# A change to a kernel

A Trainium2 kernel in Tile for eight cores. Each change is traced through the code before it is run; then its result is given, and at the end why.

## The inputs

From the reference program:

~~~python
D_MODEL = 2048
BATCH = 1
SEQ = 256
DEPTH = 1
CHUNK = 64
D_MIX = D_MODEL
D_LRU = D_MIX // 2
N_LRU_HEADS = 8
LRU_HEAD_DIM = D_LRU // N_LRU_HEADS
D_SC = D_MIX - D_LRU
N_SC_GROUPS = 16
SC_GROUP_DIM = D_SC // N_SC_GROUPS
LRU_CONV_W = 4
SC_CONV_W = 3
RG_C = 8.0
D_FF = 5632
EPS = 1e-6
D_IN = 2 * D_LRU + 3 * D_SC
kernel_name = "hybrid_rglru_shortconv_macaron_block"
_drawn_inputs = setup_float32
def setup_float32(seed: int = 0) -> dict:
    key = jax.random.key(0)
    ks = jax.random.split(key, 32)
    f32 = jnp.float32
    def nrm(k, shape, fan_in):
        return jax.random.normal(k, shape, f32) * (fan_in ** -0.5)
    def gain(k, shape):
        return 1.0 + 0.05 * jax.random.normal(k, shape, f32)
    L = DEPTH
    u = jax.random.uniform(ks[20], (L, D_LRU), f32, 0.9, 0.999)
    a0 = u ** (1.0 / RG_C)
    lam = jnp.log(a0) - jnp.log1p(-a0)
    return {
        "x": jax.random.normal(ks[0], (BATCH, SEQ, D_MODEL), f32),
        "ffn1_pre_g": gain(ks[1], (L, D_MODEL)),
        "ffn1_w_gate": nrm(ks[2], (L, D_MODEL, D_FF), D_MODEL),
        "ffn1_w_up": nrm(ks[3], (L, D_MODEL, D_FF), D_MODEL),
        "ffn1_w_down": nrm(ks[4], (L, D_FF, D_MODEL), D_FF),
        "ffn1_post_g": gain(ks[5], (L, D_MODEL)),
        "mix_pre_g": gain(ks[6], (L, D_MODEL)),
        "w_in": nrm(ks[7], (L, D_MODEL, D_IN), D_MODEL),
        "lru_conv_w": nrm(ks[8], (L, LRU_CONV_W, D_LRU), LRU_CONV_W),
        "lru_conv_b": 0.01 * jax.random.normal(ks[9], (L, D_LRU), f32),
        "lru_w_r": nrm(ks[10], (L, N_LRU_HEADS, LRU_HEAD_DIM, LRU_HEAD_DIM), LRU_HEAD_DIM),
        "lru_b_r": 0.01 * jax.random.normal(ks[11], (L, N_LRU_HEADS, LRU_HEAD_DIM), f32),
        "lru_w_i": nrm(ks[12], (L, N_LRU_HEADS, LRU_HEAD_DIM, LRU_HEAD_DIM), LRU_HEAD_DIM),
        "lru_b_i": 0.01 * jax.random.normal(ks[13], (L, N_LRU_HEADS, LRU_HEAD_DIM), f32),
        "lru_lambda": lam,
        "sc_conv_w": nrm(ks[14], (L, SC_CONV_W, D_SC), SC_CONV_W),
        "w_out": nrm(ks[15], (L, D_MIX, D_MODEL), D_MIX),
        "mix_post_g": gain(ks[16], (L, D_MODEL)),
        "ffn2_pre_g": gain(ks[17], (L, D_MODEL)),
        "ffn2_w_gate": nrm(ks[18], (L, D_MODEL, D_FF), D_MODEL),
        "ffn2_w_up": nrm(ks[19], (L, D_MODEL, D_FF), D_MODEL),
        "ffn2_w_down": nrm(ks[21], (L, D_FF, D_MODEL), D_FF),
        "ffn2_post_g": gain(ks[22], (L, D_MODEL)),
    }
def setup_float32(seed=0):
    import zlib
    import numpy as np
    out = dict(_drawn_inputs(seed))
    spreads = {}
    factors = {'lru_conv_b': 3.309, 'lru_b_r': 64.0, 'lru_b_i': 52.549, 'ffn2_post_g': 3.577}
    for name, (base, spread) in spreads.items():
        noise = np.random.default_rng([zlib.crc32(name.encode()), seed]).standard_normal(out[name].shape)
        drawn = base * np.exp(spread * noise) if base else spread * noise
        out[name] = __import__('jax').numpy.asarray(drawn.astype(out[name].dtype))
    for name, factor in factors.items():
        out[name] = (out[name] * factor).astype(out[name].dtype)
    return out
def setup_inputs():
    return {k: jnp.asarray(v).astype(jnp.bfloat16) for k, v in setup_float32(0).items()}
~~~

## The kernel

This version passes the check below.

~~~python
import concourse.tile as tile
import concourse.bass as bass
from concourse import mybir
from concourse.masks import make_identity
BF = mybir.dt.bfloat16
F32 = mybir.dt.float32
I32 = mybir.dt.int32
AX = ("core_a", "core_b", "hbm")
A = mybir.ActivationFunctionType
ALU = mybir.AluOpType
EPS = 1e-6
D = 2048
def input_shard_spec():
    spec = {}
    for f in ("ffn1", "ffn2"):
        spec[f + "_w_gate"] = (None, None, AX)
        spec[f + "_w_up"] = (None, None, AX)
        spec[f + "_w_down"] = (None, AX, None)
    spec["lru_conv_w"] = (None, None, AX)
    spec["lru_conv_b"] = (None, AX)
    spec["lru_w_r"] = (None, AX, None, None)
    spec["lru_w_i"] = (None, AX, None, None)
    spec["lru_b_r"] = (None, AX, None)
    spec["lru_b_i"] = (None, AX, None)
    spec["lru_lambda"] = (None, AX)
    spec["sc_conv_w"] = (None, None, AX)
    return spec
S = 0.41275518 ** 0.5
C1 = -1.32509287 / S
C0 = 1.91231805
MAGIC = 1597200000.0
def kernel(tc, ins, outs):
    nc = tc.nc
    pid = nc.partition_id()
    G = [list(range(8))]
    with (
        tc.sbuf_pool(name="w", bufs=1) as wp,
        tc.sbuf_pool(name="c", bufs=1) as cp,
        tc.sbuf_pool(name="s4", bufs=6) as sp4,
        tc.sbuf_pool(name="t", bufs=2) as tp,
        tc.sbuf_pool(name="big", bufs=1) as big,
        tc.psum_pool(name="ps", bufs=8) as pp,
    ):
        def bank(dtype=F32, n=512):
            return pp.tile([128, n], dtype, name="bank", tag="bank")
        def T(name, shape, dtype=F32):
            return tp.tile(shape, dtype, name=name)
        def rsqrt(x, out, name, n):
            y = T("rq_y" + name, [128, n])
            t = T("rq_t" + name, [128, n])
            nc.vector.tensor_scalar(y[:].bitcast(I32), x.bitcast(I32), -0.5, MAGIC, ALU.mult, ALU.add)
            nc.vector.scalar_tensor_tensor(t[:], y[:], S, y[:], ALU.mult, ALU.mult)
            nc.vector.tensor_tensor(t[:], t[:], x, ALU.mult)
            nc.vector.scalar_tensor_tensor(t[:], t[:], C1, t[:], ALU.add, ALU.mult)
            nc.vector.scalar_tensor_tensor(out, t[:], C0, y[:], ALU.add, ALU.mult)
        onesb = cp.tile([128, 128], BF, name="onesb")
        nc.vector.memset(onesb[:], 1.0)
        pre = cp.tile([128, 2], F32, name="pre")
        nc.scalar.activation(pre[:, 0:1], onesb[:, 0:1], A.Silu)
        warm = bank()
        for _ in range(20):
            nc.tensor.matmul(warm[:, 0:128], onesb[:], onesb[:], start=True, stop=True)
        xh = [sp4.tile([128, D], BF, name=f"xh{h}", tag="s4") for h in range(2)]
        xsrc = ins["x"][0]
        for h in range(2):
            for j in range(2):
                nc.sync.dma_start(out=xh[h][:, 1024 * j:1024 * j + 1024], in_=xsrc[128 * h:128 * h + 128, 1024 * j:1024 * j + 1024])
        grow = cp.tile([16, 128], BF, name="grow")
        nc.scalar.dma_start(out=grow[:], in_=ins["ffn1_pre_g"][0].rearrange("(a b) -> a b", b=128))
        idf = cp.tile([128, 128], F32, name="idf")
        make_identity(nc, idf[:])
        idb = cp.tile([128, 128], BF, name="idb")
        nc.vector.tensor_copy(idb[:], idf[:])
        prow_b = cp.tile([80, 128], BF, name="prow_b")
        nc.gpsimd.memset(prow_b[:], 0.0)
        q = nc.gpsimd
        for i, n in enumerate(("ffn1_post_g", "mix_pre_g", "mix_post_g", "ffn2_pre_g")):
            q.dma_start(out=prow_b[16 * i:16 * i + 16, :], in_=ins[n][0].rearrange("(a b) -> a b", b=128))
        q.dma_start(out=prow_b[64:68, :], in_=ins["lru_conv_w"][0])
        q.dma_start(out=prow_b[68:69, :], in_=ins["lru_conv_b"][:, :])
        q.dma_start(out=prow_b[69:70, :], in_=ins["lru_b_r"][0])
        q.dma_start(out=prow_b[70:71, :], in_=ins["lru_b_i"][0])
        q.dma_start(out=prow_b[71:72, :], in_=ins["lru_lambda"][:, :])
        q.dma_start(out=prow_b[72:75, :], in_=ins["sc_conv_w"][0])
        gprow = cp.tile([8, 256], BF, name="gprow")
        q.dma_start(out=gprow[:], in_=ins["ffn2_post_g"][0].rearrange("(c n) -> c n", n=256))
        flow = []
        def wdma(out, in_, depth):
            i = nc.sync.dma_start(out=out, in_=in_)
            if depth and len(flow) >= depth:
                tc.add_manual_dep(i.ins, flow[-depth].ins.name, mybir.DependencyInfo(mybir.DependencyClass.Sync, mybir.DependencyReason.DATA), reason="short DMA queue")
            flow.append(i)
        wgu = wp.tile([128, 16, 1408], BF, name="wgu")
        wdn = wp.tile([128, 6, D], BF, name="wdn")
        nc.gpsimd.memset(wdn[0:64, 0, :], 0.0)
        def load_gu(f, lo, hi, step, depth=None):
            g = ins[f + "_w_gate"][0].rearrange("(k p) n -> p k n", p=128)
            u = ins[f + "_w_up"][0].rearrange("(k p) n -> p k n", p=128)
            for k in range(lo, hi, step):
                wdma(wgu[:, k:k + step, 0:704], g[:, k:k + step, :], depth)
                wdma(wgu[:, k:k + step, 704:1408], u[:, k:k + step, :], depth)
        def load_dn(f, depth=None):
            s = ins[f + "_w_down"][0]
            wdma(wdn[64:128, 0, :], s[0:64, :], depth)
            m = s[64:704, :].rearrange("(k p) n -> p k n", p=128)
            for c in range(4):
                for a, b in ((0, 3), (3, 5)):
                    wdma(wdn[:, 1 + a:1 + b, 512 * c:512 * c + 512], m[:, a:b, 512 * c:512 * c + 512], depth)
        load_gu("ffn1", 0, 4, 1)
        xo = [sp4.tile([16, D], BF, name=f"xo{h}", tag="s4") for h in range(2)]
        for h in range(2):
            nc.sync.dma_start(out=xo[h][:], in_=xsrc[bass.ds(pid * 16 + 128 * h, 16), :])
        load_gu("ffn1", 4, 16, 1)
        load_dn("ffn1")
        win = cp.tile([128, 16, 5, 128], BF, name="win")
        wi = ins["w_in"][0].rearrange("(k p) (s n) -> p k s n", p=128, s=5)
        wri = cp.tile([128, 2, 128], BF, name="wri")
        nc.sync.dma_start(out=wri[:, 0, :], in_=ins["lru_w_r"][0, 0])
        nc.sync.dma_start(out=wri[:, 1, :], in_=ins["lru_w_i"][0, 0])
        for s in (0, 1, 3, 4, 2):
            for a, b in ((0, 6), (6, 11), (11, 16)):
                wdma(win[:, a:b, s, :], wi[:, a:b, s, bass.ds(pid * 128, 128)], 3)
        wout = cp.tile([128, 2, D], BF, name="wout")
        for c in range(2):
            for a in range(2):
                wdma(wout[:, a, 1024 * c:1024 * c + 1024], ins["w_out"][0][bass.ds(pid * 128 + 1024 * a, 128), 1024 * c:1024 * c + 1024], 3)
        sel = cp.tile([128, 16], BF, name="sel")
        with nc.allow_low_precision("0/1 matrix"):
            nc.vector.tensor_reduce(out=sel[:], in_=idf[:].rearrange("p (r t) -> p t r", r=8), axis=mybir.AxisListType.X, op=ALU.add)
        onesd = cp.tile([128, 128], BF, name="onesd")
        nc.gpsimd.memset(onesd[:], 1.0 / D)
        onesf = cp.tile([128, 128], F32, name="onesf")
        nc.gpsimd.memset(onesf[:], 1.0)
        epsm = cp.tile([128, 128], F32, name="epsm")
        nc.gpsimd.memset(epsm[:], EPS / 128)
        hids = [cp.tile([128, 6, 128], BF, name=f"hid{h}") for h in range(2)]
        for h in range(2):
            nc.gpsimd.memset(hids[h][0:64, 0, :], 0.0)
        rec = [cp.tile([128, D], BF, name=f"rec{h}") for h in range(2)]
        ev = [cp.tile([128, 8, 16, 16], BF, name=f"ev{h}") for h in range(2)]
        rbx = [cp.tile([128, 8, 16], F32, name=f"rbx{h}") for h in range(2)]
        recf = [t[:].rearrange("p (r n) -> p r n", r=8) for t in rec]
        evf = [t[:].rearrange("p r a t -> p r (a t)") for t in ev]
        shared = [t[:] for t in rec + ev + rbx]
        with tc.collective(replica_groups=G, shared_outs=shared, sems=36) as cc, tc.manual_schedule(engines={mybir.EngineType.PE, mybir.EngineType.Pool, mybir.EngineType.Activation}):
            sems = list(cc.sems)
            def bcast(dst, src, **kw):
                s = sems.pop(0)
                n = cc.remote_dma_broadcast_einops(dst, src, remote_sem=s, **kw)
                cc.wait_inc(s, n, acquire=[dst])
            def mm(out, l, r, st, sp_):
                nc.tensor.matmul(out, l, r, start=st, stop=sp_)
            g1pre = cp.tile([128, 16], F32, name="g1pre")
            uT0 = [cp.tile([128, 16, 128], BF, name=f"uT0{h}") for h in range(2)]
            hT = [cp.tile([128, 16, 16], F32, name=f"hT{h}") for h in range(2)]
            hg = [cp.tile([128, 16, 16], F32, name=f"hg{h}") for h in range(2)]
            pg_ = bank(BF, 1024)
            nc.tensor.transpose(pg_[:, 0:16], grow[:], idb[0:16, 0:16])
            nc.vector.tensor_copy(g1pre[:], pg_[:, 0:16])
            for h in range(2):
                db0 = 0
                for gi, n in enumerate((4, 3, 4, 2, 3)):
                    pt = bank(BF, 1024)
                    for i in range(n):
                        nc.tensor.transpose(pt[:, 128 * i:128 * i + 128], xh[h][:, 128 * (db0 + i):128 * (db0 + i) + 128], idb[:])
                    if gi % 2 == 0:
                        nc.vector.tensor_tensor(uT0[h][:, db0:db0 + n, :], pt[:, 0:128 * n].rearrange("p (a b) -> p a b", a=n), g1pre[:, db0:db0 + n].unsqueeze(2).to_broadcast([128, n, 128]), ALU.mult)
                    else:
                        for i in range(n):
                            nc.scalar.activation(uT0[h][:, db0 + i, :], pt[:, 128 * i:128 * i + 128], A.Copy, scale=g1pre[:, db0 + i:db0 + i + 1])
                    db0 += n
            rb0 = [cp.tile([128, 128], F32, name=f"rb0{h}") for h in range(2)]
            def x_rstd(h):
                junk = sp4.tile([128, D], BF, name="junk", tag="s4")
                ss = T("ss", [128, 2])
                rs = T("rs0", [128, 1])
                nc.scalar.activation(junk[:], xh[h][:], A.Square, accum_out=ss[:, 0:1])
                nc.vector.tensor_scalar(ss[:, 1:2], ss[:, 0:1], 1.0 / D, EPS, ALU.mult, ALU.add)
                rsqrt(ss[:, 1:2], rs[:], "1", 1)
                dg = T("dg", [128, 128])
                nc.vector.tensor_scalar(dg[:], idf[:], rs[:], None, ALU.mult)
                def f():
                    b = bank()
                    mm(b[:, 0:128], onesf[:], dg[:], True, True)
                    nc.vector.tensor_copy(rb0[h][:], b[:, 0:128])
                return f
            pT = cp.tile([128, 80], F32, name="pT")
            g1post, gmpre, gmpost, g2pre = [pT[:, 16 * i:16 * i + 16] for i in range(4)]
            sp = cp.tile([128, 8], F32, name="sp")
            c4, n4 = sp[:, 1:2], sp[:, 2:3]
            gpg = cp.tile([128, 2, 16], F32, name="gpg")
            dcw = cp.tile([128, 10, 128], BF, name="dcw")
            e16 = cp.tile([128, 16], F32, name="e16")
            bd = cp.tile([128, 128], F32, name="bd")
            rep = cp.tile([8, 16, 8], BF, name="rep")
            gpf = cp.tile([128, 256], F32, name="gpf")
            def params():
                pb = bank(BF, 1024)
                nc.tensor.transpose(pb[:, 0:80], prow_b[:], idb[0:80, 0:80])
                nc.vector.tensor_copy(pT[:], pb[:, 0:80])
                nc.vector.tensor_scalar(g1post, g1post, 0.5, None, ALU.mult)
                nc.vector.tensor_tensor(gpg[:, 0, :], g1post, gmpre, ALU.mult)
                nc.vector.tensor_tensor(gpg[:, 1, :], gmpost, g2pre, ALU.mult)
                nc.scalar.activation(sp[:, 0:1], pT[:, 71:72], A.Softplus, scale=-1.0)
                nc.scalar.activation(sp[:, 3:4], sp[:, 0:1], A.Silu)
                nc.vector.tensor_scalar(sp[:, 1:2], sp[:, 0:1], -4.0, None, ALU.mult)
                nc.vector.tensor_scalar(sp[:, 2:3], sp[:, 0:1], 4.0, None, ALU.mult)
                for j, col in enumerate((64, 65, 66, 67, 68, 69, 70, 72, 73, 74)):
                    nc.vector.tensor_scalar(dcw[:, j, :], idf[:], pT[:, col:col + 1], None, ALU.mult)
                nc.vector.tensor_reduce(out=e16[:], in_=idf[:].rearrange("p (t c) -> p t c", c=8), axis=mybir.AxisListType.X, op=ALU.add)
                nc.vector.tensor_scalar(bd[:].rearrange("p (t c) -> p t c", c=8), e16[:].unsqueeze(2).to_broadcast([128, 16, 8]), 1.0 / D, None, ALU.mult)
                nc.vector.tensor_copy(rep[:], idf[0:8, 0:8].unsqueeze(1).to_broadcast([8, 16, 8]))
                b = bank()
                mm(b[:, 0:256], rep[:].rearrange("k t c -> k (t c)"), gprow[:], True, True)
                nc.vector.tensor_scalar(gpf[:], b[:, 0:256], 0.5, None, ALU.mult)
            def res_x(h):
                px = bank()
                for db in range(16):
                    mm(px[:, 16 * db:16 * db + 16], xo[h][:, 128 * db:128 * db + 128], idb[0:16, 0:16], True, True)
                nc.vector.tensor_copy(hT[h][:], px[:, 0:256].rearrange("p (a b) -> p a b", a=16))
                nc.gpsimd.tensor_tensor(hg[h][:], hT[h][:], gmpre.unsqueeze(2).to_broadcast([128, 16, 16]), ALU.mult)
            class Mix:
                def __init__(self):
                    self.ev = []
                def add(self, t, fn):
                    self.ev.append((t, fn))
                    self.ev.sort(key=lambda e: e[0])
                def due(self):
                    while self.ev and self.ev[0][0] <= 0:
                        self.ev.pop(0)[1]()
                def run(self, fill):
                    for cost, fn in fill:
                        self.due()
                        fn()
                        self.ev = [(t - cost, f) for t, f in self.ev]
                def need(self, e, attr):
                    while not getattr(e, attr):
                        self.wait(max(0.0, self.ev[0][0]))
                def wait(self, dt):
                    self.ev = [(t - dt, f) for t, f in self.ev]
                    self.due()
                def flush(self):
                    while self.ev:
                        self.wait(self.ev[0][0])
            mix = Mix()
            def spin(n):
                b = bank()
                for _ in range(n):
                    mm(b[:, 0:128], onesb[:], onesb[:], True, True)
            class GU:
                def __init__(self, mov, rb, hid):
                    self.mov, self.rb, self.hid, self.b, self.k = mov, rb, hid, None, 0
                def one(self, i, k, first, last):
                    if self.b is None:
                        self.b = [bank() for _ in range(3)]
                    mm(self.b[i // 4][:, 128 * (i % 4):128 * (i % 4) + 128], wgu[:, k, 128 * i:128 * i + 128], self.mov(k), first, last)
                TAIL = 4
                def step(self):
                    k = self.k
                    if k < 16 - self.TAIL:
                        self.k += 1
                        mix.run([(0.066, lambda i=i: self.one(i, k, k == 0 and i % 4 == 0, False)) for i in range(11)])
                        return
                    self.k = 16
                    self.begin()
                    for i in range(11):
                        mix.run([(0.066, lambda k=k: self.one(i, k, False, k == 15 and i in (3, 7, 10))) for k in range(16 - self.TAIL, 16)])
                        if i in (3, 7, 10):
                            self.finish(i)
                def begin(self):
                    self.gm = big.tile([128, 6, 128], F32, name="gm")
                    self.sil = big.tile([128, 6, 128], F32, name="sil")
                def finish(self, i):
                    b = [x[:].rearrange("p (a n) -> p a n", a=4) for x in self.b]
                    gm, sil, hid = self.gm, self.sil, self.hid
                    rb = lambda n, lo=0: self.rb[lo:128].unsqueeze(1).to_broadcast([128 - lo, n, 128])
                    if i == 3:
                        nc.vector.tensor_tensor(gm[:, 0:4, :], b[0], rb(4), ALU.mult)
                        nc.scalar.activation(sil[64:128, 0:4, :], gm[0:64, 0:4, :], A.Silu)
                        nc.scalar.activation(sil[0:64, 1:5, :], gm[64:128, 0:4, :], A.Silu)
                    elif i == 7:
                        nc.vector.tensor_tensor(gm[:, 4:6, :], b[1][:, 0:2, :], rb(2), ALU.mult)
                        nc.vector.tensor_tensor(hid[64:128, 0, :], sil[64:128, 0, :], gm[64:128, 5, :], ALU.mult)
                        nc.scalar.activation(sil[64:128, 4:6, :], gm[0:64, 4:6, :], A.Silu)
                        nc.scalar.activation(sil[0:64, 5, :], gm[64:128, 4, :], A.Silu)
                        nc.vector.tensor_tensor(sil[:, 1:3, :], sil[:, 1:3, :], rb(2), ALU.mult)
                        nc.vector.tensor_tensor(hid[:, 1:3, :], sil[:, 1:3, :], b[1][:, 2:4, :], ALU.mult)
                        nc.vector.tensor_tensor(sil[:, 3:6, :], sil[:, 3:6, :], rb(3), ALU.mult)
                    else:
                        nc.vector.tensor_tensor(hid[:, 3:6, :], sil[:, 3:6, :], b[2][:, 0:3, :], ALU.mult)
            def down_block(c, lhs, w, part, after, split=False, act=(0, 1, 2, 3)):
                b = [None]
                n = len(lhs)
                def cols(v):
                    if split:
                        return v.rearrange("p (c n) -> p c n", n=256)[:, 4 * (c % 2):4 * (c % 2) + 4, 128 * (c // 2):128 * (c // 2) + 128]
                    return v[:, 512 * c:512 * c + 512]
                def ps(v):
                    return v.rearrange("p (c n) -> p c n", n=128) if split else v
                def f(i):
                    if i == 0:
                        b[0] = bank()
                    mm(ps(b[0][:]), lhs[i][0](), cols(w[:, lhs[i][1], :]), i == 0, i == n - 1)
                    if i == n - 1:
                        if c not in act:
                            nc.vector.tensor_copy(cols(part[:]), ps(b[0][:]))
                        else:
                            nc.scalar.copy(cols(part[:]), ps(b[0][:]))
                        after(c)
                mix.run([(0.263, lambda i=i: f(i)) for i in range(n)])
            def ffn_lhs(gu):
                return [((lambda k=k: gu.hid[:, k, :]), k) for k in range(6)]
            class Exchange:
                def __init__(self, s, gpost, gpre, gpg, offs):
                    self.offs = offs
                    self.s, self.h, self.gpost, self.gpre, self.gpg = s, s % 2, gpost, gpre, gpg
                    self.part = sp4.tile([128, D], BF, name="part", tag="s4")
                    self.red_b = None
                    self.sent_u = self.sent_r = False
                def piece(self, c):
                    h = self.h
                    bcast(rec[h][:, 512 * c:512 * c + 512], self.part[:, 512 * c:512 * c + 512], rearrange="R (S t) c -> S (R t) c")
                    if self.offs:
                        mix.add(self.offs[c // 3], lambda: self.red(c))
                def red(self, c):
                    h = self.h
                    if c == 0:
                        self.red_b = bank()
                    for i in range(4):
                        db = 4 * c + i
                        mm(self.red_b[:, 16 * db:16 * db + 16], rec[h][:, 128 * db:128 * db + 128], sel[:], True, True)
                    if c == 3:
                      with tc.high_priority():
                        r = self.red_b[:, 0:256]
                        r3 = r.rearrange("p (a t) -> p a t", a=16)
                        self.sq = T("sq", [128, 16, 16], BF)
                        nc.scalar.activation(self.sq[:].rearrange("p a t -> p (a t)"), r, A.Square)
                        self.rgg = T("rgg", [128, 16, 16])
                        nc.vector.tensor_tensor(self.rgg[:], r3, self.gpg.unsqueeze(2).to_broadcast([128, 16, 16]), ALU.mult)
                        self.rg = T("rg", [128, 16, 16])
                        nc.vector.tensor_tensor(self.rg[:], r3, self.gpost.unsqueeze(2).to_broadcast([128, 16, 16]), ALU.mult)
                        if self.offs:
                            mix.add(self.offs[2], self.stat1)
                def rstd(self, sq, out):
                    b = bank()
                    mm(b[:, 0:16], epsm[:], onesf[:, 0:16], True, False)
                    for a in range(16):
                        mm(b[:, 0:16], onesd[:], sq[:, a, :], False, a == 15)
                    rsqrt(b[:, 0:16], out, "16", 16)
                def stat1(self):
                    with tc.high_priority():
                        self.stat1_()
                    self.sent_u = True
                    if self.offs:
                        mix.add(self.offs[3], self.stat2)
                def stat1_(self):
                    h = self.h
                    rs = T("rs", [128, 16])
                    self.rstd(self.sq, rs[:])
                    us = T("us", [128, 16, 16], BF)
                    t = T("ut", [128, 16, 16])
                    for j in range(2):
                        sl = slice(8 * j, 8 * j + 8)
                        nc.vector.tensor_tensor(t[:, sl, :], self.rgg[:, sl, :], rs[:].unsqueeze(1).to_broadcast([128, 8, 16]), ALU.mult)
                        nc.vector.tensor_tensor(us[:, sl, :], t[:, sl, :], hg[h][:, sl, :], ALU.add)
                        bcast(ev[h][:, :, sl, :].rearrange("p r a t -> p r (a t)"), us[:, sl, :].rearrange("p a t -> p (a t)"), repeat="R p f -> S p R f")
                    t1 = T("t1", [128, 16, 16])
                    nc.vector.tensor_tensor(t1[:], self.rg[:], rs[:].unsqueeze(1).to_broadcast([128, 16, 16]), ALU.mult)
                    nc.vector.tensor_tensor(hT[h][:], t1[:], hT[h][:], ALU.add)
                    self.sq2 = T("sq2", [128, 16, 16], BF)
                    nc.scalar.activation(self.sq2[:], hT[h][:], A.Square)
                def stat2(self):
                    rs = T("rs2", [128, 16])
                    with tc.high_priority():
                        self.rstd(self.sq2, rs[:])
                        bcast(rbx[self.h][:], rs[:], repeat="R p f -> S p R f")
                    self.sent_r = True
                    if self.s < 2:
                        nc.vector.tensor_tensor(hg[self.h][:], hT[self.h][:], g2pre.unsqueeze(2).to_broadcast([128, 16, 16]), ALU.mult)
                    if self.s >= 2:
                        hrow_prep(self.h)
            hrow = [cp.tile([128, 2, 128], F32, name=f"hrow{h}") for h in range(2)]
            def hrow_prep(h):
                h2c = big.tile([128, 2, 16, 8], F32, name="h2c")
                for i in range(2):
                    nc.gpsimd.tensor_copy(h2c[:, i, :, :], hT[h][:].rearrange("p (c i) t -> p i t c", i=2)[:, i, :, :])
                def tr():
                    b = bank()
                    for i in range(2):
                        nc.tensor.transpose(b[:, 128 * i:128 * i + 128], h2c[:, i].rearrange("p t c -> p (t c)"), idf[:])
                    nc.vector.tensor_copy(hrow[h][:], b[:, 0:256].rearrange("p (j n) -> p j n", j=2))
                mix.add(6.0, tr)
            gu = [GU(lambda k, h=h: uT0[h][:, k, :], rb0[h][:], hids[h]) for h in range(2)]
            xr = [x_rstd(h) for h in range(2)]
            ex = [Exchange(0, g1post, gmpre, gpg[:, 0, :], (4.0, 3.5, 0.8, 3.2))]
            side = {3: params, 5: xr[0], 6: xr[1], 8: lambda: res_x(0), 9: lambda: res_x(1)}
            gu[0].step()
            for k in range(1, 13):
                gu[0].step()
                if 2 <= k < 12:
                    gu[1].step()
                if k in side:
                    side[k]()
            gu[1].step()
            gu[1].step()
            for c in range(3):
                down_block(c, ffn_lhs(gu[0]), wdn, ex[0].part, ex[0].piece)
            gu[1].step()
            down_block(3, ffn_lhs(gu[0]), wdn, ex[0].part, ex[0].piece)
            ex.append(Exchange(1, g1post, gmpre, gpg[:, 0, :], None))
            for c in range(4):
                down_block(c, ffn_lhs(gu[1]), wdn, ex[1].part, ex[1].piece)
                if c == 1:
                    nc.scalar.activation(sp[:, 4:5], ex[1].part[:, 0:1], A.Exp)
            load_gu("ffn2", 0, 16, 2, 2)
            xbuf = cp.tile([128, 4 + 256], BF, name="xbuf")
            vbuf = cp.tile([128, 2 + 256], BF, name="vbuf")
            hs = cp.tile([128, 256], F32, name="hs")
            nc.gpsimd.memset(xbuf[:, 0:3], 0.0)
            nc.gpsimd.memset(vbuf[:, 0:2], 0.0)
            class Mixer:
                def __init__(self, h):
                    self.h, self.o = h, 128 * h
                    self.y = T("y", [128, 2, 128], BF)
                    self.rb = rbx[h][:].rearrange("p r t -> p (r t)")
                def zin(self, s, out):
                    mix.run([(0.066, lambda k=k: mm(out, win[:, k, s, :], ev[self.h][:, :, k, :], k == 0, k == 15)) for k in range(16)])
                def x(self):
                    o = self.o
                    self.zx = bank()
                    mix.need(ex[self.h], "sent_u")
                    self.zin(0, self.zx[:, 0:128])
                    mix.need(ex[self.h], "sent_r")
                    nc.vector.tensor_tensor(xbuf[:, 3 + o:3 + o + 128], self.zx[:, 0:128], self.rb, ALU.mult)
                def gate(self):
                    self.zg = bank()
                    self.zin(1, self.zg[:, 0:128])
                    gz = T("gz", [128, 128])
                    q = T("gq", [128, 128])
                    nc.vector.tensor_tensor(gz[:], self.zg[:, 0:128], self.rb, ALU.mult)
                    nc.scalar.activation(q[:], gz[:], A.Square)
                    nc.vector.scalar_tensor_tensor(q[:], q[:], 1.0 / 0.044715, gz[:], ALU.add, ALU.mult)
                    nc.scalar.activation(q[:], q[:], A.Tanh, scale=0.7978845608028654 * 0.044715)
                    nc.vector.scalar_tensor_tensor(q[:], q[:], 1.0, gz[:], ALU.add, ALU.mult)
                    self.gelu = q
                def conv(self):
                    o = self.o
                    pc = self.zx[:, 128:256]
                    mm(pc, dcw[:, 4, :], onesb[:], True, False)
                    for k in range(4):
                        mm(pc, dcw[:, k, :], xbuf[:, o + k:o + k + 128], False, k == 3)
                    self.xc = T("xc", [128, 128], BF)
                    nc.vector.tensor_copy(self.xc[:], pc)
                def gates(self):
                    h, o = self.h, self.o
                    pg = bank()
                    for j in range(2):
                        mm(pg[:, 128 * j:128 * j + 128], dcw[:, 5 + j, :], onesb[:], j == 0, False)
                    for j in range(2):
                        mm(pg[:, 128 * j:128 * j + 128], wri[:, j, :], self.xc[:], False, j == 1)
                    tri = T("tri", [128, 2, 128])
                    nc.scalar.activation(tri[:].rearrange("p a b -> p (a b)"), pg[:, 0:256], A.Tanh, scale=0.5)
                    a = T("a", [128, 128])
                    a2 = T("a2", [128, 128])
                    th = T("th", [128, 128])
                    nc.scalar.activation(a[:], tri[:, 0, :], A.Exp, scale=c4, bias=c4)
                    nc.scalar.activation(th[:], tri[:, 0, :], A.Tanh, scale=n4, bias=n4)
                    nc.scalar.activation(a2[:], a[:], A.Square)
                    m2 = T("m2", [128, 128])
                    nc.vector.scalar_tensor_tensor(m2[:], a2[:], 1.0, th[:], ALU.add, ALU.mult)
                    bx = T("bx", [128, 128])
                    nc.vector.scalar_tensor_tensor(bx[:], tri[:, 1, :], 1.0, self.xc[:], ALU.add, ALU.mult)
                    rm = T("rm", [128, 128])
                    rsqrt(m2[:], rm[:], "128", 128)
                    nc.vector.tensor_tensor(bx[:], bx[:], m2[:], ALU.mult)
                    nc.vector.tensor_tensor(bx[:], bx[:], rm[:], ALU.mult)
                    init = 0.0 if h == 0 else hs[:, 127:128]
                    nc.vector.tensor_tensor_scan(hs[:, o:o + 128], a[:], bx[:], init, ALU.mult, ALU.add)
                    nc.vector.scalar_tensor_tensor(self.y[:, 0, :], self.gelu[:], 0.25, hs[:, o:o + 128], ALU.mult, ALU.mult)
                def c(self):
                    self.zc = bank()
                    self.zin(3, self.zc[:, 0:128])
                    rb2 = T("rb2", [128, 128])
                    nc.scalar.activation(rb2[:], self.rb, A.Square)
                    self.cs = T("cs", [128, 128])
                    nc.vector.tensor_tensor(self.cs[:], self.zc[:, 0:128], rb2[:], ALU.mult)
                def xx(self):
                    o = self.o
                    self.zin(4, self.zg[:, 128:256])
                    nc.vector.tensor_tensor(vbuf[:, 2 + o:2 + o + 128], self.zg[:, 128:256], self.cs[:], ALU.mult)
                def b(self):
                    self.zin(2, self.zc[:, 128:256])
                    self.bs = T("bs", [128, 128])
                    nc.vector.tensor_tensor(self.bs[:], self.zc[:, 128:256], self.rb, ALU.mult)
                def sc(self):
                    o = self.o
                    pv = self.zx[:, 256:384]
                    for k in range(3):
                        mm(pv, dcw[:, 7 + k, :], vbuf[:, o + k:o + k + 128], k == 0, k == 2)
                    nc.vector.tensor_tensor(self.y[:, 1, :], pv, self.bs[:], ALU.mult)
                def out(self, e):
                    lhs = [((lambda: self.y[:, 1, :]), 1), ((lambda: self.y[:, 0, :]), 0)]
                    for c in range(4):
                        down_block(c, lhs, wout, e.part, e.piece)
            m = [Mixer(0), Mixer(1)]
            mix.need(ex[0], "sent_r")
            m[0].x()
            ex[1].red(0)
            m[0].gate()
            ex[1].red(1)
            m[0].conv()
            ex[1].red(2)
            m[0].c()
            ex[1].red(3)
            m[0].gates()
            m[0].xx()
            ex[1].stat1()
            m[0].b()
            m[0].sc()
            spin(16)
            ex[1].stat2()
            m[1].x()
            m[1].gate()
            ex.append(Exchange(2, gmpost, g2pre, gpg[:, 1, :], None))
            m[0].out(ex[2])
            m[1].conv()
            m[1].c()
            m[1].gates()
            ex[2].red(0)
            ex[2].red(1)
            m[1].xx()
            ex[2].red(2)
            ex[2].red(3)
            m[1].b()
            ex[2].stat1()
            m[1].sc()
            spin(16)
            ex[2].stat2()
            ex.append(Exchange(3, gmpost, g2pre, gpg[:, 1, :], (4.0, 3.5, 0.8, 3.2)))
            m[1].out(ex[3])
            nc.scalar.activation(sp[:, 5:6], m[1].y[:, 0, 0:1], A.Silu)
            mix.need(ex[2], "sent_u")
            gu2 = [GU(lambda k, h=h: ev[h][:, :, k, :], rbx[h][:].rearrange("p r t -> p (r t)"), hids[h]) for h in range(2)]
            for k in range(12):
                gu2[0].step()
                if k == 6:
                    load_dn("ffn2", 3)
                if k >= 8:
                    mix.need(ex[3], "sent_u")
                    gu2[1].step()
            mix.need(ex[2], "sent_r")
            gu2[0].step()
            mix.need(ex[3], "sent_r")
            while gu2[1].k < 16:
                gu2[1].step()
            def final(h, part_):
                st = {}
                def red(j):
                    if j == 0:
                        st["b"] = bank()
                    b = st["b"]
                    for r in range(8):
                        mm(b[:, 128 * j:128 * j + 128], idb[:], recf[h][:, r, 128 * j:128 * j + 128], r == 0, r == 7)
                    if j == 1:
                        junk = T("junkf", [128, 256], BF)
                        ss = T("ssf", [128, 1])
                        nc.scalar.activation(junk[:], b[:, 0:256], A.Square, accum_out=ss[:])
                        fg = T("fg", [128, 256])
                        nc.vector.tensor_tensor(fg[:], b[:, 0:256], gpf[:], ALU.mult)
                        st["ss"], st["fg"] = ss, fg
                        mix.add(0.4, stat)
                def stat():
                    b = bank()
                    mm(b[:, 0:1], epsm[:], onesf[:, 0:1], True, False)
                    mm(b[:, 0:1], bd[:], st["ss"][:], False, True)
                    ms = T("msf", [128, 2])
                    rsqrt(b[:, 0:1], ms[:, 1:2], "f", 1)
                    ob = T("ob", [128, 256], BF)
                    nc.vector.scalar_tensor_tensor(ob[:], st["fg"][:], ms[:, 1:2], hrow[h][:].rearrange("p j n -> p (j n)"), ALU.mult, ALU.add)
                    bcast(evf[h], ob[:], repeat="R p f -> S p R f")
                    dst = outs[0][0][128 * h:128 * h + 128, :].rearrange("(r t) (c n) -> (t c) r n", r=8, n=256)
                    nc.sync.dma_start(out=dst, in_=evf[h])
                def send(c):
                    if c % 2 == 1:
                        j = c // 2
                        bcast(recf[h][:, :, 128 * j:128 * j + 128], part_[:].rearrange("p (c n) -> p c n", n=256)[:, :, 128 * j:128 * j + 128], rearrange="R (S t) c n -> S (t c) R n")
                        mix.add(4.0 if j == 0 else 3.0, lambda: red(j))
                return send
            for h in range(2):
                part_ = sp4.tile([128, D], BF, name="part", tag="s4")
                snd = final(h, part_)
                for c in range(4):
                    down_block(c, ffn_lhs(gu2[h]), wdn, part_, snd, True, act=(1, 3))
            mix.flush()
~~~

## The check

Each version is built for the chip and then run in the instruction-level simulator with its race detector on. The run must end, and the outputs must be finite and agree with the reference within bounds. A version can fail by a data race, a semaphore race, a deadlock, NaN or inf, wrong values, a read of memory that it has not written, or a refusal by the build. The simulator fills memory that was never written with NaN and refuses most reads of bytes that still belong to an earlier tile. Tile gives a tile its slot at its first write; tiles of one tag take their slots in the order in which the code first writes them, while other ready work may be reordered; a deadlock over slots is found when the kernel is built. The race detector takes semaphore waits and drains, with what follows from them, as order. Queue order serves between TensorE's matmuls and transposes, except in the row-tile case below; on another engine it does not order a compute instruction's write after an earlier compute instruction's read, whatever the distance. It also counts as data races, when nothing orders them, two engines on one PSUM bank and 32-partition quadrant, reads included; two matmuls from different row tiles of one tiling mode into one bank and quadrant; and two Pool instructions in which different Q7 cores both read or both write the same 16 partitions, the cores being counted from each operand's start partition. A wait on an engine's compute instruction covers its earlier compute instructions. Most reads of SBUF or PSUM bytes last written under another tensor's name are refused, padding included.

## Change 1, to the kernel above

~~~diff
--- before.py
+++ after.py
@@ -142,7 +142,7 @@
         recf = [t[:].rearrange("p (r n) -> p r n", r=8) for t in rec]
         evf = [t[:].rearrange("p r a t -> p r (a t)") for t in ev]
         shared = [t[:] for t in rec + ev + rbx]
-        with tc.collective(replica_groups=G, shared_outs=shared, sems=36) as cc, tc.manual_schedule(engines={mybir.EngineType.PE, mybir.EngineType.Pool, mybir.EngineType.Activation}):
+        with tc.collective(replica_groups=G, shared_outs=shared, sems=36) as cc, tc.manual_schedule(engines={mybir.EngineType.PE, mybir.EngineType.Pool, mybir.EngineType.Activation, mybir.EngineType.DVE}):
             sems = list(cc.sems)
             def bcast(dst, src, **kw):
                 s = sems.pop(0)
@@ -153,7 +153,6 @@
             g1pre = cp.tile([128, 16], F32, name="g1pre")
             uT0 = [cp.tile([128, 16, 128], BF, name=f"uT0{h}") for h in range(2)]
             hT = [cp.tile([128, 16, 16], F32, name=f"hT{h}") for h in range(2)]
-            hg = [cp.tile([128, 16, 16], F32, name=f"hg{h}") for h in range(2)]
             pg_ = bank(BF, 1024)
             nc.tensor.transpose(pg_[:, 0:16], grow[:], idb[0:16, 0:16])
             nc.vector.tensor_copy(g1pre[:], pg_[:, 0:16])
@@ -188,7 +187,6 @@
             g1post, gmpre, gmpost, g2pre = [pT[:, 16 * i:16 * i + 16] for i in range(4)]
             sp = cp.tile([128, 8], F32, name="sp")
             c4, n4 = sp[:, 1:2], sp[:, 2:3]
-            gpg = cp.tile([128, 2, 16], F32, name="gpg")
             dcw = cp.tile([128, 10, 128], BF, name="dcw")
             e16 = cp.tile([128, 16], F32, name="e16")
             bd = cp.tile([128, 128], F32, name="bd")
@@ -199,8 +197,6 @@
                 nc.tensor.transpose(pb[:, 0:80], prow_b[:], idb[0:80, 0:80])
                 nc.vector.tensor_copy(pT[:], pb[:, 0:80])
                 nc.vector.tensor_scalar(g1post, g1post, 0.5, None, ALU.mult)
-                nc.vector.tensor_tensor(gpg[:, 0, :], g1post, gmpre, ALU.mult)
-                nc.vector.tensor_tensor(gpg[:, 1, :], gmpost, g2pre, ALU.mult)
                 nc.scalar.activation(sp[:, 0:1], pT[:, 71:72], A.Softplus, scale=-1.0)
                 nc.scalar.activation(sp[:, 3:4], sp[:, 0:1], A.Silu)
                 nc.vector.tensor_scalar(sp[:, 1:2], sp[:, 0:1], -4.0, None, ALU.mult)
@@ -218,7 +214,6 @@
                 for db in range(16):
                     mm(px[:, 16 * db:16 * db + 16], xo[h][:, 128 * db:128 * db + 128], idb[0:16, 0:16], True, True)
                 nc.vector.tensor_copy(hT[h][:], px[:, 0:256].rearrange("p (a b) -> p a b", a=16))
-                nc.gpsimd.tensor_tensor(hg[h][:], hT[h][:], gmpre.unsqueeze(2).to_broadcast([128, 16, 16]), ALU.mult)
             class Mix:
                 def __init__(self):
                     self.ev = []
@@ -280,10 +275,10 @@
                         nc.scalar.activation(sil[0:64, 1:5, :], gm[64:128, 0:4, :], A.Silu)
                     elif i == 7:
                         nc.vector.tensor_tensor(gm[:, 4:6, :], b[1][:, 0:2, :], rb(2), ALU.mult)
+                        nc.vector.tensor_tensor(sil[:, 1:3, :], sil[:, 1:3, :], rb(2), ALU.mult)
                         nc.vector.tensor_tensor(hid[64:128, 0, :], sil[64:128, 0, :], gm[64:128, 5, :], ALU.mult)
                         nc.scalar.activation(sil[64:128, 4:6, :], gm[0:64, 4:6, :], A.Silu)
                         nc.scalar.activation(sil[0:64, 5, :], gm[64:128, 4, :], A.Silu)
-                        nc.vector.tensor_tensor(sil[:, 1:3, :], sil[:, 1:3, :], rb(2), ALU.mult)
                         nc.vector.tensor_tensor(hid[:, 1:3, :], sil[:, 1:3, :], b[1][:, 2:4, :], ALU.mult)
                         nc.vector.tensor_tensor(sil[:, 3:6, :], sil[:, 3:6, :], rb(3), ALU.mult)
                     else:
@@ -311,17 +306,18 @@
             def ffn_lhs(gu):
                 return [((lambda k=k: gu.hid[:, k, :]), k) for k in range(6)]
             class Exchange:
-                def __init__(self, s, gpost, gpre, gpg, offs):
-                    self.offs = offs
-                    self.s, self.h, self.gpost, self.gpre, self.gpg = s, s % 2, gpost, gpre, gpg
+                def __init__(self, s, gpost, gpre, offs=None):
+                    self.s, self.h, self.gpost, self.gpre, self.offs = s, s % 2, gpost, gpre, offs
                     self.part = sp4.tile([128, D], BF, name="part", tag="s4")
                     self.red_b = None
                     self.sent_u = self.sent_r = False
+                def later(self, i, fn):
+                    if self.offs:
+                        mix.add(self.offs[i], fn)
                 def piece(self, c):
                     h = self.h
                     bcast(rec[h][:, 512 * c:512 * c + 512], self.part[:, 512 * c:512 * c + 512], rearrange="R (S t) c -> S (R t) c")
-                    if self.offs:
-                        mix.add(self.offs[c // 3], lambda: self.red(c))
+                    self.later(c // 3, lambda: self.red(c))
                 def red(self, c):
                     h = self.h
                     if c == 0:
@@ -330,17 +326,12 @@
                         db = 4 * c + i
                         mm(self.red_b[:, 16 * db:16 * db + 16], rec[h][:, 128 * db:128 * db + 128], sel[:], True, True)
                     if c == 3:
-                      with tc.high_priority():
                         r = self.red_b[:, 0:256]
-                        r3 = r.rearrange("p (a t) -> p a t", a=16)
                         self.sq = T("sq", [128, 16, 16], BF)
                         nc.scalar.activation(self.sq[:].rearrange("p a t -> p (a t)"), r, A.Square)
-                        self.rgg = T("rgg", [128, 16, 16])
-                        nc.vector.tensor_tensor(self.rgg[:], r3, self.gpg.unsqueeze(2).to_broadcast([128, 16, 16]), ALU.mult)
                         self.rg = T("rg", [128, 16, 16])
-                        nc.vector.tensor_tensor(self.rg[:], r3, self.gpost.unsqueeze(2).to_broadcast([128, 16, 16]), ALU.mult)
-                        if self.offs:
-                            mix.add(self.offs[2], self.stat1)
+                        nc.vector.tensor_tensor(self.rg[:], r.rearrange("p (a t) -> p a t", a=16), self.gpost.unsqueeze(2).to_broadcast([128, 16, 16]), ALU.mult)
+                        self.later(2, self.stat1)
                 def rstd(self, sq, out):
                     b = bank()
                     mm(b[:, 0:16], epsm[:], onesf[:, 0:16], True, False)
@@ -348,35 +339,28 @@
                         mm(b[:, 0:16], onesd[:], sq[:, a, :], False, a == 15)
                     rsqrt(b[:, 0:16], out, "16", 16)
                 def stat1(self):
-                    with tc.high_priority():
-                        self.stat1_()
-                    self.sent_u = True
-                    if self.offs:
-                        mix.add(self.offs[3], self.stat2)
-                def stat1_(self):
                     h = self.h
                     rs = T("rs", [128, 16])
                     self.rstd(self.sq, rs[:])
-                    us = T("us", [128, 16, 16], BF)
-                    t = T("ut", [128, 16, 16])
-                    for j in range(2):
-                        sl = slice(8 * j, 8 * j + 8)
-                        nc.vector.tensor_tensor(t[:, sl, :], self.rgg[:, sl, :], rs[:].unsqueeze(1).to_broadcast([128, 8, 16]), ALU.mult)
-                        nc.vector.tensor_tensor(us[:, sl, :], t[:, sl, :], hg[h][:, sl, :], ALU.add)
-                        bcast(ev[h][:, :, sl, :].rearrange("p r a t -> p r (a t)"), us[:, sl, :].rearrange("p a t -> p (a t)"), repeat="R p f -> S p R f")
                     t1 = T("t1", [128, 16, 16])
                     nc.vector.tensor_tensor(t1[:], self.rg[:], rs[:].unsqueeze(1).to_broadcast([128, 16, 16]), ALU.mult)
                     nc.vector.tensor_tensor(hT[h][:], t1[:], hT[h][:], ALU.add)
+                    us = T("us", [128, 16, 16], BF)
+                    for j in range(2):
+                        sl = slice(8 * j, 8 * j + 8)
+                        nc.vector.tensor_tensor(us[:, sl, :], hT[h][:, sl, :], self.gpre[:, sl].unsqueeze(2).to_broadcast([128, 8, 16]), ALU.mult)
+                        bcast(ev[h][:, :, sl, :].rearrange("p r a t -> p r (a t)"), us[:, sl, :].rearrange("p a t -> p (a t)"), repeat="R p f -> S p R f")
+                    self.sent_u = True
+                    self.later(3, self.hsq)
+                def hsq(self):
                     self.sq2 = T("sq2", [128, 16, 16], BF)
-                    nc.scalar.activation(self.sq2[:], hT[h][:], A.Square)
+                    nc.scalar.activation(self.sq2[:], hT[self.h][:], A.Square)
+                    self.later(4, self.stat2)
                 def stat2(self):
                     rs = T("rs2", [128, 16])
-                    with tc.high_priority():
-                        self.rstd(self.sq2, rs[:])
-                        bcast(rbx[self.h][:], rs[:], repeat="R p f -> S p R f")
+                    self.rstd(self.sq2, rs[:])
+                    bcast(rbx[self.h][:], rs[:], repeat="R p f -> S p R f")
                     self.sent_r = True
-                    if self.s < 2:
-                        nc.vector.tensor_tensor(hg[self.h][:], hT[self.h][:], g2pre.unsqueeze(2).to_broadcast([128, 16, 16]), ALU.mult)
                     if self.s >= 2:
                         hrow_prep(self.h)
             hrow = [cp.tile([128, 2, 128], F32, name=f"hrow{h}") for h in range(2)]
@@ -392,7 +376,7 @@
                 mix.add(6.0, tr)
             gu = [GU(lambda k, h=h: uT0[h][:, k, :], rb0[h][:], hids[h]) for h in range(2)]
             xr = [x_rstd(h) for h in range(2)]
-            ex = [Exchange(0, g1post, gmpre, gpg[:, 0, :], (4.0, 3.5, 0.8, 3.2))]
+            ex = [Exchange(0, g1post, gmpre, (3.5, 2.4, 0.8, 2.0, 0.6))]
             side = {3: params, 5: xr[0], 6: xr[1], 8: lambda: res_x(0), 9: lambda: res_x(1)}
             gu[0].step()
             for k in range(1, 13):
@@ -406,12 +390,11 @@
             for c in range(3):
                 down_block(c, ffn_lhs(gu[0]), wdn, ex[0].part, ex[0].piece)
             gu[1].step()
+            nc.scalar.activation(sp[:, 4:5], gu[1].sil[:, 5, 0:1], A.Exp)
             down_block(3, ffn_lhs(gu[0]), wdn, ex[0].part, ex[0].piece)
-            ex.append(Exchange(1, g1post, gmpre, gpg[:, 0, :], None))
+            ex.append(Exchange(1, g1post, gmpre))
             for c in range(4):
                 down_block(c, ffn_lhs(gu[1]), wdn, ex[1].part, ex[1].piece)
-                if c == 1:
-                    nc.scalar.activation(sp[:, 4:5], ex[1].part[:, 0:1], A.Exp)
             load_gu("ffn2", 0, 16, 2, 2)
             xbuf = cp.tile([128, 4 + 256], BF, name="xbuf")
             vbuf = cp.tile([128, 2 + 256], BF, name="vbuf")
@@ -439,10 +422,14 @@
                     q = T("gq", [128, 128])
                     nc.vector.tensor_tensor(gz[:], self.zg[:, 0:128], self.rb, ALU.mult)
                     nc.scalar.activation(q[:], gz[:], A.Square)
+                    self.gelu, self.gz = q, gz
+                def gelu1(self):
+                    q, gz = self.gelu, self.gz
                     nc.vector.scalar_tensor_tensor(q[:], q[:], 1.0 / 0.044715, gz[:], ALU.add, ALU.mult)
                     nc.scalar.activation(q[:], q[:], A.Tanh, scale=0.7978845608028654 * 0.044715)
+                def gelu2(self):
+                    q, gz = self.gelu, self.gz
                     nc.vector.scalar_tensor_tensor(q[:], q[:], 1.0, gz[:], ALU.add, ALU.mult)
-                    self.gelu = q
                 def conv(self):
                     o = self.o
                     pc = self.zx[:, 128:256]
@@ -466,13 +453,18 @@
                     nc.scalar.activation(a[:], tri[:, 0, :], A.Exp, scale=c4, bias=c4)
                     nc.scalar.activation(th[:], tri[:, 0, :], A.Tanh, scale=n4, bias=n4)
                     nc.scalar.activation(a2[:], a[:], A.Square)
-                    m2 = T("m2", [128, 128])
-                    nc.vector.scalar_tensor_tensor(m2[:], a2[:], 1.0, th[:], ALU.add, ALU.mult)
-                    bx = T("bx", [128, 128])
-                    nc.vector.scalar_tensor_tensor(bx[:], tri[:, 1, :], 1.0, self.xc[:], ALU.add, ALU.mult)
+                    self.tri, self.a, self.a2, self.th = tri, a, a2, th
+                def lru1(self):
+                    self.bx, self.m2 = T("bx", [128, 128]), T("m2", [128, 128])
+                    bx, m2 = self.bx, self.m2
+                    nc.vector.scalar_tensor_tensor(bx[:], self.tri[:, 1, :], 1.0, self.xc[:], ALU.add, ALU.mult)
+                    nc.vector.scalar_tensor_tensor(m2[:], self.a2[:], 1.0, self.th[:], ALU.add, ALU.mult)
+                    nc.vector.tensor_tensor(bx[:], bx[:], m2[:], ALU.mult)
+                def lru2(self):
+                    h, o = self.h, self.o
+                    bx, a = self.bx, self.a
                     rm = T("rm", [128, 128])
-                    rsqrt(m2[:], rm[:], "128", 128)
-                    nc.vector.tensor_tensor(bx[:], bx[:], m2[:], ALU.mult)
+                    rsqrt(self.m2[:], rm[:], "128", 128)
                     nc.vector.tensor_tensor(bx[:], bx[:], rm[:], ALU.mult)
                     init = 0.0 if h == 0 else hs[:, 127:128]
                     nc.vector.tensor_tensor_scan(hs[:, o:o + 128], a[:], bx[:], init, ALU.mult, ALU.add)
@@ -506,26 +498,35 @@
             mix.need(ex[0], "sent_r")
             m[0].x()
             ex[1].red(0)
+            ex[1].red(1)
             m[0].gate()
-            ex[1].red(1)
             m[0].conv()
+            m[0].gelu1()
             ex[1].red(2)
             m[0].c()
+            m[0].gates()
+            m[0].gelu2()
+            m[0].lru1()
             ex[1].red(3)
-            m[0].gates()
             m[0].xx()
             ex[1].stat1()
+            m[0].lru2()
+            ex[1].hsq()
             m[0].b()
             m[0].sc()
-            spin(16)
+            spin(24)
             ex[1].stat2()
             m[1].x()
+            ex.append(Exchange(2, gmpost, g2pre))
+            m[0].out(ex[2])
             m[1].gate()
-            ex.append(Exchange(2, gmpost, g2pre, gpg[:, 1, :], None))
-            m[0].out(ex[2])
             m[1].conv()
+            m[1].gelu1()
             m[1].c()
             m[1].gates()
+            nc.scalar.activation(sp[:, 5:6], m[1].a2[:, 0:1], A.Silu)
+            m[1].gelu2()
+            m[1].lru1()
             ex[2].red(0)
             ex[2].red(1)
             m[1].xx()
@@ -533,12 +534,13 @@
             ex[2].red(3)
             m[1].b()
             ex[2].stat1()
+            m[1].lru2()
+            ex[2].hsq()
             m[1].sc()
             spin(16)
+            ex.append(Exchange(3, gmpost, g2pre, (3.5, 2.4, 0.8, 2.0, 0.6)))
+            m[1].out(ex[3])
             ex[2].stat2()
-            ex.append(Exchange(3, gmpost, g2pre, gpg[:, 1, :], (4.0, 3.5, 0.8, 3.2)))
-            m[1].out(ex[3])
-            nc.scalar.activation(sp[:, 5:6], m[1].y[:, 0, 0:1], A.Silu)
             mix.need(ex[2], "sent_u")
             gu2 = [GU(lambda k, h=h: ev[h][:, :, k, :], rbx[h][:].rearrange("p r t -> p (r t)"), hids[h]) for h in range(2)]
             for k in range(12):
~~~

### Trace

1. The hunks in order.
- `manual_schedule`: adds `mybir.EngineType.DVE`, so VectorE also runs in the written order.
- `hg` and `gpg` tiles: removed, with their writers in `params`, `res_x` and `stat2`.
- `GU.finish`, i == 7: the `sil[:, 1:3, :]` by `rb(2)` product moves up two VectorE places.
- `Exchange`: `gpg` argument gone, `offs` optional, helper `later`; `rgg` gone; `us` now comes from `hT`; `hsq` split off from `stat1`; offsets go from (4.0, 3.5, 0.8, 3.2) to (3.5, 2.4, 0.8, 2.0, 0.6).
- The Exp preload on `sp[:, 4:5]` now reads `gu[1].sil`.
- `Mixer`: `gate` splits into `gate`/`gelu1`/`gelu2`, and `gates` into `gates`/`lru1`/`lru2`.
- Driver: calls reordered, `spin(24)`, Silu preload from `m[1].a2`, `ex[2].stat2()` after `m[1].out(ex[3])`.

2. VectorE in written order: can it wait on something later? Dependencies among the printed instructions follow the order of the code. A cycle would need a slot whose previous tile has an accessor after the new tile's first write. `gz`, `gq`, `tri`, `a`, `a2`, `th`, `bx`, `m2` each have one instance per Mixer, and pool "t" has two slots per tag, so none of these reuses a slot. `sq`, `rg`, `sq2`, `us`, `t1` have four instances: instance 2 replaces instance 0, whose last reader precedes `m[0].x()` by `mix.need(ex[0], "sent_r")`. Instance 3 replaces instance 1, finished by `ex[1].stat2()`. No cycle there.

3. Banks, eight slots. In the m[0] stretch zx, red_b, zg, zc and pg are live together: five. In the m[1] stretch `m[0].out` takes one transient bank per block beside zx; later zx, zg, zc, pg, red_b again make five. During gu2: three, plus three from k = 8, plus `red_b` and a statistics or `tr` bank, at most eight. The count fits.

4. Removed names. `hg` was read only in the old `stat1_`; the new `us` reads `hT[h][:, sl, :]` and `self.gpre`, both written earlier (`res_x`, `params`). Algebraically `hT*gpre` equals the old `rgg*rs + hg`, since `rgg` was r·gpost·gpre. `gpg` has no remaining reader. Values hold.

5. `finish`, i == 7: are `sil[:, 1:3]` bytes written? At i == 3, ScalarE writes `sil[64:128, 0:4]` and `sil[0:64, 1:5]`, which covers 1:3 on all 128 partitions. The Exp preload reads `gu[1].sil[:, 5, 0:1]`: lanes 64–127 come from `sil[64:128, 4:6]`, lanes 0–63 from `sil[0:64, 5, :]`. Covered, and `sp[:, 4:5]` feeds nothing printed.

6. Split Mixer methods. `gelu2` precedes `lru2`, which multiplies `self.gelu` into `self.y[:, 0, :]`; `lru1` sets `self.bx` and `self.m2` before `lru2`. `m[0].lru2()` precedes `m[0].out`, and `m[1].lru2()` precedes `m[1].out(ex[3])`. The scan of m[1] reads `hs[:, 127:128]`, written by m[0]'s. `a2` exists when the Silu preload reads it, as `gates` is the line above.

7. New offsets. `piece(c)` does `self.later(c // 3, lambda: self.red(c))`, so c = 0, 1, 2 wait 3.5 and c = 3 waits 2.4. `red` depends on order: c == 0 makes `self.red_b = bank()`, each c fills columns 64c to 64c+63, and c == 3 then reads `self.red_b[:, 0:256]`. `Mix.add` sorts by remaining time. Can red(3) overtake? It does if piece 3 follows piece 1 or 2 by less than 1.1.

8. ex[0]: blocks have six items of 0.263, so 1.578 each, and between c = 2 and c = 3 comes `gu[1].step()` in its tail, 44 items of 0.066 = 2.9. Piece 3 follows piece 2 by about 4.5, far above 1.1. Order 0, 1, 2, 3 holds.

9. ex[1] and ex[2] have `offs=None`; their red calls are written out as 0, 1, 2, 3. No queue is involved.

10. ex[3]: `m[1].out(ex[3])` calls `down_block` with `lhs` of two entries, so a block costs 2 × 0.263 = 0.526. The piece runs inside the second item, before its cost is subtracted. With the clock at 0 when `out` starts:
- piece 0 at 0.263, red(0) due 3.763;
- piece 1 at 0.789, red(1) due 4.289;
- piece 2 at 1.315, red(2) due 4.815;
- piece 3 at 1.841, red(3) due 1.841 + 2.4 = 4.241.
red(3) sorts before red(1) and red(2). With the old offsets the times were 4.263, 4.789, 5.315 and 5.341, in order.

11. Does anything drain the queue in order first? `out` ends at 2.104 with nothing due. `ex[2].stat2()` only adds `tr` at +6.0, due 8.104. `mix.need(ex[2], "sent_u")` returns at once, since `ex[2].stat1()` already set it. Then `gu2[0].step()` runs items of 0.066: red(0) fires after 3.763; at 2.104 + 33 × 0.066 = 4.282 red(3) is due, while red(1), at 4.289, is not. Even if both were due, the list is sorted and pops red(3) first. It is settled while the program is traced, on every core.

12. Consequence. At that point ex[3]'s `red_b` has columns 0–63 from red(0) and 192–255 from red(3). The ScalarE Square on `r` and the `rg` product read columns 0–255, including 64–191, which no matmul has written under this tile. The slot has been recycled many times, so those bytes belong to an earlier bank tile, which the simulator refuses to read. Red(1) and red(2) write them only later in the order of the trace, so no semaphore can bring them before the read.

13. Remaining places. Semaphores: 4 × (4 + 2 + 1) + 2 × 3 = 34 of 36, unchanged. `h2c` has one slot: ex[2]'s `tr` is due at 8.104. red(3) at 4.282 puts ex[3]'s `stat1` near 5.1, `hsq` near 7.1 and `stat2` near 7.7, so ex[3]'s `hrow_prep` would come before ex[2]'s `tr`.

14. Step 13's last point is a possible second fault: the new `h2c` is first written on Pool, waiting for the release of the old one, whose reader `tr` comes later in TensorE's order. That is not in itself a cycle: the old `tr` needs only the old `h2c`, and TensorE reaches it unless something before it needs the new one. The matmuls between need no ex[3] `h2c`. Whatever the Pool queue holds behind that wait, such as the printed broadcasts if issued there, is not traced here.

15. Weighing. The slot order in 14 is uncertain; the read in step 12, at ex[3]'s red(3), is certain on every schedule. The forecast is that the version fails by reading PSUM columns of `red_b` that this tile never wrote, since 2.4 against 3.5 lets red(3) overtake red(1) and red(2) for the two-item blocks of `m[1].out`.

Verdict before the run: it reads memory that it has not written, or goes out of bounds (chance of passing: 4 in 100).

### Result

The version read memory that it had not written, or went out of bounds.

~~~text
concourse.bass_interp.WorkerFailure: Worker process crashed during simulation: 1 (exit code 1), 2 (exit code 1), 5 (exit code 1), 6 (exit code 1), 8 (exit code 1)
Worker 1 raised RuntimeError: Attempt to read data for psum tensor bank_1591 (id: 63) accessed memory that's potentially conflicting with
- bank_1507 (line 45, id: 55)
~~~

## Trying a fix

Steps 10 to 12 found this: `bank_1591` (id 63), read in worker 1, is likely ex[3]'s `red_b`, and `bank_1507` (id 55) the earlier tile still owning its unwritten columns. ex[3] needs a second offset above 2.974; ex[0]'s 2.4 is safe by step 8.

~~~diff
--- before.py
+++ after.py
@@ -539,5 +539,5 @@
             m[1].sc()
             spin(16)
-            ex.append(Exchange(3, gmpost, g2pre, (3.5, 2.4, 0.8, 2.0, 0.6)))
+            ex.append(Exchange(3, gmpost, g2pre, (3.5, 3.5, 0.8, 2.0, 0.6)))
             m[1].out(ex[3])
             ex[2].stat2()
~~~

red(3) becomes due at 5.341, after red(2) at 4.815, so all 256 columns are written before they are read. stat1, hsq and stat2 follow no earlier than 6.141, 8.141 and 8.741. The first `tr`, due at 8.104, therefore precedes ex[3]'s `hrow_prep`, closing step 13's h2c inversion too. At most eight banks are live. A fault in the new VectorE order, hidden by the crash, remains the main risk. Chance of passing: 87 in 100.

The patched version passed the check.

The run confirms that raising exchange 3's second offset to 3.5 removes the refused read; it passed the simulator and was not run on a chip. This cures the fault: the four reds are due at 3.763, 4.289, 4.815 and 5.341, in order. Only the last of these is the time from before change 1. The patch gives up the earlier `red(3)` of exchange 3 and, with it, the earlier `stat1`, `hsq` and `stat2` of that exchange. It does not prove the removal of the `h2c` inversion necessary. `red` still has no order guard, so exchange 0's 2.4 relies on the length of its blocks: six items of 0.263 put at least 1.578 between two pieces, above the 1.1 between the two offsets, even without the `gu[1].step()` before the last block.

## Why change 1 failed

The deciding rule is the check's own: most reads of bytes that still belong to an earlier tile are refused, and this one is. `Mix.add` sorts by time alone and knows nothing of the columns that `red(3)` reads. Before the change only the delays protected the order: 4.0 and 3.5 gave 5.315 for `red(2)` and 5.341 for `red(3)`, a margin of 0.026.

A chip would be harmed: the code sums stale bank contents into `hT` and sends them, and the Trainium skill's PSUM page says that PSUM data is not reset within a process (not run).

The trace in hindsight. Right by the right cause. Steps 7 and 10 decided it, and recounting gives the same figures; 33 items after 2.104 do reach 4.282.

Step 1 is false where it says the product "moves up two VectorE places": it passes only the `hid[64:128, 0, :]` product, one place. Nothing rested on it.

Steps 13 and 14 raised a doubt over `h2c`. The failing version had that inversion and still got through the build, where a deadlock over slots is found, into simulation. Its crash left the rest of the doubt open, and the patched version no longer has the inversion: `tr` is due at 8.104, before exchange 3's `stat2` at 8.741 or later.

To carry over. When a change alters delays in a sorted issue queue, compute every event's due time for each caller's block length, and check that a consumer which reads the whole tile cannot pop before the events that write its parts.
